# A change to a kernel

A Trainium2 kernel in raw Bass. Each change is traced through the code before it is run; then its result is given, and at the end why.

## The inputs

From the reference program:

~~~python
D_MODEL = 1024
BATCH = 1
SEQ = 512
DEPTH = 1
DEC_BATCH = 8
DEC_SEQ = 1
PAST_LEN = 2048
PAGE_SIZE = 128
H_A = 4
DK_A = 128
DV_A = 128
W_QK_A = H_A * DK_A
W_V_A = H_A * DV_A
C_CONV = 2 * W_QK_A + W_V_A
CONV_W = 4
CHUNK = 64
H_B = 8
HD_B = 64
W_B = H_B * HD_B
MOBA_BLOCK = 256
MOBA_TOPK = 3
Q_BLOCK = 64
ROPE_THETA = 500000.0
ROT_DIM = HD_B // 4
D_FF = 4 * D_MODEL
EPS = 1e-6
SPLIT_SIZES = (C_CONV, W_V_A, H_A, H_A, W_B, W_B, W_B, D_MODEL, D_MODEL)
N_IN = C_CONV + W_V_A + 2 * H_A + 3 * W_B + 2 * D_MODEL
F32 = jnp.float32
kernel_name = 'hybrid_gated_delta_moba_step'
_drawn_inputs = setup_inputs
def setup_inputs(seed: int = 0) -> dict:
    key = jax.random.key(seed)
    keys = jax.random.split(key, 20)
    n_pages = PAST_LEN // PAGE_SIZE
    n_pool = (DEC_BATCH * n_pages * 5) // 4
    def normal(k, shape, scale):
        return jax.random.normal(k, shape, F32) * scale
    def gain(k, shape):
        return 1.0 + normal(k, shape, 0.02)
    perm = jax.random.permutation(keys[4], n_pool)
    page_table = perm[:DEC_BATCH * n_pages].reshape(DEC_BATCH, n_pages).astype(jnp.int32)
    dt = jnp.exp(jax.random.uniform(keys[9], (DEPTH, H_A), F32, math.log(1e-3), math.log(1e-1)))
    return {
        'x_prompt': normal(keys[0], (BATCH, SEQ, D_MODEL), 1.0),
        'x_sample': normal(keys[1], (DEC_BATCH, DEC_SEQ, D_MODEL), 1.0),
        'cache_k': normal(keys[2], (DEPTH, n_pool, PAGE_SIZE, H_B, HD_B), 1.0),
        'cache_v': normal(keys[3], (DEPTH, n_pool, PAGE_SIZE, H_B, HD_B), 1.0),
        'page_table': page_table,
        'state_delta': normal(keys[5], (DEPTH, DEC_BATCH, H_A, DK_A, DV_A), 0.05),
        'state_conv': normal(keys[6], (DEPTH, DEC_BATCH, CONV_W - 1, C_CONV), 1.0),
        'norm1_w': gain(keys[7], (DEPTH, D_MODEL)),
        'w_in': normal(keys[8], (DEPTH, D_MODEL, N_IN), D_MODEL ** -0.5),
        'conv_w': normal(keys[10], (DEPTH, CONV_W, C_CONV), CONV_W ** -0.5),
        'a_log': jnp.log(jax.random.uniform(keys[11], (DEPTH, H_A), F32, 1.0, 16.0)),
        'dt_bias': dt + jnp.log(-jnp.expm1(-dt)),
        'delta_norm_w': gain(keys[12], (DEPTH, DV_A)),
        'w_proj_a': normal(keys[13], (DEPTH, W_V_A, D_MODEL), W_V_A ** -0.5),
        'w_proj_b': normal(keys[14], (DEPTH, W_B, D_MODEL), W_B ** -0.5),
        'w_out': normal(keys[15], (DEPTH, D_MODEL, D_MODEL), D_MODEL ** -0.5),
        'norm2_w': gain(keys[16], (DEPTH, D_MODEL)),
        'w_up': normal(keys[17], (DEPTH, D_MODEL, D_FF), D_MODEL ** -0.5),
        'w_down': normal(keys[18], (DEPTH, D_FF, D_MODEL), D_FF ** -0.5),
        'norm_f_w': gain(keys[19], (D_MODEL,)),
    }
def setup_inputs(seed=0):
    import zlib
    import numpy as np
    out = dict(_drawn_inputs(seed))
    spreads = {}
    factors = {'delta_norm_w': 65.478,
     'norm2_w': 9.353,
     'norm_f_w': 23.397,
     'cache_k': 4.447,
     'cache_v': 4.073}
    for name, (base, spread) in spreads.items():
        noise = np.random.default_rng([zlib.crc32(name.encode()), seed]).standard_normal(out[name].shape)
        drawn = base * np.exp(spread * noise) if base else spread * noise
        out[name] = jnp.asarray(drawn.astype(out[name].dtype))
    for name, factor in factors.items():
        out[name] = (out[name] * factor).astype(out[name].dtype)
    return out
~~~

## The kernel

This version passes the check below. Parts that the changes do not touch are left out, as marked.

~~~python
from contextlib import ExitStack
import numpy as np
import concourse.bass as bass
from concourse import mybir
ALU = mybir.AluOpType
ACT = mybir.ActivationFunctionType
AX = mybir.AxisListType
F32 = mybir.dt.float32
F32R = mybir.dt.float32r
I32 = mybir.dt.int32
U8 = mybir.dt.uint8
P = 128
DM = 1024
SEQ = 512
NS = 8
NT = SEQ + NS
KT = DM // P
PAST = 2048
PAGE = 128
NPAGE = PAST // PAGE
HA, DA = 4, 128
CC = 3 * HA * DA
CW = 4
HB, DB = 8, 64
WB = HB * DB
NBLK = 8
TOPK = 3
ROT = DB // 4
HALF = ROT // 2
DFF = 4 * DM
EPS = 1e-6
BIG = 1e30
CHUNK = 128
NCH = SEQ // CHUNK
NORM_AT, TURN_AT = 0, 2
NA = HB * SEQ // P
ATT_SCALE = DB ** -0.5
Q_SCALE = DA ** -0.5
C_Z, C_BA, C_Q, C_K, C_V, C_GA, C_GB = 1536, 2048, 2056, 2568, 3080, 3592, 4616
UNITS1 = ([("q", j, C_Q + P * j) for j in range(4)] + [("ba", 0, C_BA)]
          + [("k", j, C_K + P * j) for j in range(4)] + [("v", j, C_V + P * j) for j in range(4)]
          + [("c", j, P * j) for j in range(12)] + [("z", j, C_Z + P * j) for j in range(4)])
N1 = len(UNITS1)
U_GATE = N1
U_MERGE = U_GATE + 16
U_OUT = U_MERGE + 8
U_MLP = U_OUT + 8
NU = U_MLP + 64
K_ID, K_ONE, K_TRI, K_PAST, K_LT8, K_ROPE = 0, 128, 256, 384, 896, 960
K_PAGE = K_ROPE + 5 * ROT
K_PICK = K_PAGE + HB
K_N = K_PICK + 4
LEVELS = 7
TILES = (4, 0, 1, 2, 3)
SPLIT_ORDER = (0, 2, 1, 3, 4, 6, 5, 7)
STAGES = (["sums", "decays", "turn", "products", "start"]
          + [f"{part}{lv}" for lv in range(1, LEVELS) for part in ("left", "right")]
          + ["inverse_k", "new_v", "new_state", "normalise", "turn_out", "keep_out"])
LAG = 4
def delta_order():
    slots = [[(stage, c) for c in range(p, NCH, 2) for stage in STAGES] for p in range(2)]
    n = len(slots[0])
    order = []
    for i in range(n + LAG):
        if i < n:
            order.append(slots[0][i])
        if i >= LAG:
            order.append(slots[1][i - LAG])
    return order
GROUPS = NS * NPAGE // 2
ROUNDS = GROUPS // 2
U_C, U_Z, U_TURN = 13, 25, 7
S_ROWS = 98
NC12, NWOVEN = U_Z - U_C, N1 - U_C
# ... lines 75 to 81 stand in the diff
def delta_fill():
    fill = [[] for _ in range(len(delta_order()))]
    for i in range(GROUPS - KEYS_BEFORE):
        fill[i - (i >= 9)].append(("key", i))
    quarters = [0, 1, 1, 2, 2, 3, 3, 6, 8, 9, 10, 11, 13, 14, 16, 17, 18, 19, 20, 21, 36, 42, 43, 45, 46, 47, 48, 82, 83, 88, 89]
    for i, at in enumerate(quarters):
        fill[at].append(("gate", 5 + i))
    for name, at in (("sm_prep", 2), ("sm_bcast", 4), ("sm_bc", 4), ("sm_turn", 8), ("sm_delta", 9), ("sm_osq", 10), ("sm_osum", 12),
                     ("sm_oms", 13), ("sel_turn", 15), ("sel_red", 16), ("sel2_turn", 17), ("select", 18), ("bias", 20),
                     ("lg_bias", 21), ("lg_exp", 21), ("row_sums", 22), ("den", 25), ("den_out", 26), ("sm_oroot", 36), ("sm_on", 39),
                     ("sm_oh", 40), ("sm_onl", 41)):
        fill[at].append((name, 0))
    for u, at in ((3, 3), (4, 6), (5, 14), (6, 19), (7, 30), (8, 47), (9, 60)):
        fill[at].insert(0, ("low", u))
    for half in range(2):
        fill[5 + half].append(("sm_kv", half))
        fill[6 + half].append(("sm_rows", half))
    for k in range(3):
        fill[11 + k].append(("tail", k))
        fill[12 + k].append(("tail_out", k))
    for r in range(ROUNDS_DELTA):
        at = 24 + 13 * r // 5 + (r == 24)
        fill[at].append(("round", r))
        if r % 4 == 3:
            fill[at + 1].append(("mask", r // 4))
            if r == 15:
                fill[at + 2].append(("turn_values", 0))
    return fill
R_N1, R_N2, R_CW, R_DN, R_NF, R_N = 0, 8, 16, 64, 65, 73
def constants():
    i = np.arange(P)
    c = np.zeros((P, K_N), np.float32)
    c[:, K_ID:K_ID + P] = np.eye(P)
    c[:, K_ONE:K_ONE + P] = 1.0
    c[:, K_TRI:K_TRI + P] = i[:, None] <= i[None, :]
    c[:, K_PAST + SEQ - P:K_PAST + SEQ] = np.where(i[None, :] <= i[:, None], 0.0, -BIG)
    n = np.arange(8)
    c[:, K_LT8:K_LT8 + 64] = (n[None, :] < n[:, None]).reshape(1, 64)
    inv = np.exp(np.arange(HALF, dtype=np.float32) * np.float32(-2.0 * np.log(500000.0) / ROT))
    pos = np.full((5, P), PAST, np.float32)
    pos[:4] = np.arange(SEQ).reshape(4, P)
    ang = pos.T[:, :, None] * inv
    c[:, K_ROPE:K_PAGE] = np.concatenate([np.cos(ang), np.sin(ang)], -1).reshape(P, 5 * ROT)
    c[:, K_PAGE:K_PICK] = (i // 4 % HB)[:, None] == np.arange(HB)[None, :]
    c[:, K_PICK:] = ((i % 4) ^ (i // 32))[:, None] == np.arange(4)[None, :]
    m = np.zeros((P, LEVELS - 1, P), np.float32)
    for lv in range(LEVELS - 1):
        s = 1 << lv
        low = ((i[:, None] // s) % 2 == 1) & (i[None, :] // s == i[:, None] // s - 1)
        m[:, lv] = low.T if lv else low
    return c, m.reshape(P, (LEVELS - 1) * P)
class Link:
    def __init__(self, eng, sem):
        self.eng, self.sem, self.n = eng, sem, 0
    def __call__(self, ins):
        self.n = self.n + 1
        ins.then_inc(self.sem, 1)
        self.eng.wait_ge(self.sem, self.n)
def hybrid_step(nc, const_f, const_m, x_prompt, x_sample, cache_k, cache_v, page_table, state_delta, state_conv,
                norm1_w, w_in, conv_w, a_log, dt_bias, delta_norm_w, w_proj_a, w_proj_b, w_out, norm2_w,
                w_up, w_down, norm_f_w, y_prompt, y_sample, k_prompt, v_prompt, sd_prompt, sc_prompt,
                k_sample, v_sample, sd_sample, sc_sample):
    ht_dram = nc.dram_tensor("ht_dram", [P, KT, NT], F32, kind="Internal").ap()
    qb_dram = nc.dram_tensor("qb_dram", [NS, WB], F32, kind="Internal").ap()
    xp, xs = x_prompt[0], x_sample.rearrange("b s d -> (b s) d")
    ck = cache_k[0].rearrange("n l h d -> n l (h d)")
    cv = cache_v[0].rearrange("n l h d -> n l (h d)")
    with ExitStack() as ctx:
        pos = [16512]
        def at(name, shape, dt=F32, offset=None):
            size = int(np.prod(shape[1:])) * (1 if dt == U8 else 4)
            if offset is None:
                offset = pos[0]
                pos[0] += (size + 31) // 32 * 32
            return nc.alloc_sbuf_tensor_at(name, shape, dt, offset=offset)
        w_raw = at("w_raw", [P, 4, KT, P])
        split_at = pos[0]
        w_high = at("w_high", [P, 2, KT, P], F32R)
        w_low = at("w_low", [P, 2, KT, P], F32R)
        xh = at("xh", [P, KT, NT], F32R)
# ... lines 162 to 523 left out
        def _(g):
# ... lines 525 to 532 left out
                link(g.tensor_tensor(tmp[3], x1, sin, ALU.mult))
                link(g.tensor_tensor(x1, tmp[0], tmp[1], ALU.subtract))
                return g.tensor_tensor(x2, tmp[2], tmp[3], ALU.add)
            def rotate_keys():
                g.wait_ge(S["mt_out"], 8)
                g.wait_ge(S["rope_k"], 1)
                x = mtqk[:, :, WB:].rearrange("p t (h d) -> p t h d", d=DB)
                tmp = [rtmp[:, i].rearrange("p (t h d) -> p t h d", t=4, d=HALF) for i in range(2)]
                c4 = [bc(rope[:, 0:4, o:o + HALF].rearrange("p t (o d) -> p t o d", o=1), [P, 4, HB, HALF])
                      for o in (0, HALF)]
                rotate(x, c4[0], c4[1], [tmp[0][:, :, 0:8], tmp[0][:, :, 8:16], tmp[1][:, :, 0:8], tmp[1][:, :, 8:16]])\
                    .then_inc(S["rope_k"], 1)
            def rotate_new_key():
                g.wait_ge(S["mts_out"], 8)
                x = mts[:, WB:2 * WB].rearrange("b (h d) -> b h d", d=DB)
                cs = [bc(rope[0:NS, 4:5, o:o + HALF], [NS, HB, HALF]) for o in (0, HALF)]
                rotate(x, cs[0], cs[1], [t[0:NS, :].rearrange("b (h d) -> b h d", d=HALF) for t in (s1, s2, s3, s4)])\
                    .then_inc(S["rope_k"], 1)
                g.wait_ge(S["rope_k"], 3)
                g.tensor_tensor(otmp[:], mts[:, 0:WB], mts[:, WB:2 * WB], ALU.mult).then_inc(S["rope_k"], 1)
            def new_row_taps():
                g.wait_ge(unit_out, U_C + NC12)
                wcv = fw[:, R_CW:R_CW + 48].rearrange("p (i t) -> p t i", t=12)
                new = bc(wcv[:, :, 3:4], [P, 12, NS])
                link(g.tensor_tensor(cvs[:], tail[:, :, 3:], new, ALU.mult))
                for i in range(CW - 1):
                    link(g.tensor_tensor(xp4[:, :, :, i], xp4[:, :, :, i], bc(wcv[:, :, i:i + 1], [P, 12, NS]), ALU.mult))
                    ins = g.tensor_tensor(cvs[:], cvs[:], xp4[:, :, :, i], ALU.add)
                    if i < CW - 2:
                        link(ins)
                    else:
                        ins.then_inc(S["bd_out"], 1)
            def new_row_silu():
                g.wait_ge(*done("sm_tanh"))
                link(g.tensor_tensor(xp4[:, :, :, 0], xp4[:, :, :, 0], cvs[:], ALU.mult))
                g.tensor_tensor(cvs[:], cvs[:], xp4[:, :, :, 0], ALU.add).then_inc(S["bd_out"], 1)
            def new_row_factors():
                g.wait_ge(*done("sm_eg"))
                g.wait_ge(*done("gate_ready"))
                eye3 = bc(cf[0:NS, K_ID:K_ID + NS].rearrange("r (b o) -> r b o", o=1), [NS, NS, HA])
                g.tensor_tensor(bd64[:, 0:32].rearrange("r (b h) -> r b h", b=NS),
                                bc(eg8[:].rearrange("r (o h) -> r o h", o=1), [NS, NS, HA]), eye3, ALU.mult)\
                    .then_inc(S["bd_out"], 1)
                g.tensor_tensor(bd64[:, 32:64].rearrange("r (b h) -> r b h", b=NS),
                                bc(beta[0:NS, 4:5, :], [NS, NS, HA]), eye3, ALU.mult).then_inc(S["bd_out"], 1)
            def key_factors():
                g.wait_ge(*done("egc_out"))
                g.tensor_tensor(ckb[:], nbeta[:, 0:NCH], egc[:], ALU.mult).then_inc(S["bd_out"], 1)
            def upper_decays(c):
                p = c % 2
                g.wait_ge(S["dec_n"], c + 1)
                if c >= 2:
                    g.wait_ge(S["o_sums"], c - 1)
                g.tensor_tensor(qkt[:, p], An[:, p], bc(cf[:, K_TRI:K_TRI + P].rearrange("p (o t) -> p o t", o=1), [P, HA, P]),
                                ALU.mult).then_inc(S["dec_t"], 1)
            behind = {}
            taken = 0
            for u in range(U_C):
                behind[taken + 1] = u + (4 if u == U_C - 2 else 3)
                taken += keys_in_unit(u)
            for n in range(NA):
                if n and n % 2 == 0:
                    behind[taken + keys_in_step(n)] = U_C + 2 + n // 2
                taken += keys_in_step(n)
            behind[KEYS_BEFORE] = U_GATE + 2
            ahead_of_step = [sum(keys_in_unit(u) for u in range(U_C))]
            for n in range(NA):
                ahead_of_step.append(ahead_of_step[-1] + keys_in_step(n))
            low_at = {ahead_of_step[HB * c + 12]: c for c in range(3)}
            for b in range(NS):
                for r in range(8):
                    if b * 8 + r in low_at:
                        c = low_at[b * 8 + r]
                        g.wait_ge(S["onb_h_out"], c + 1)
                        g.tensor_tensor(onb_l[:, :, c * P:(c + 1) * P], by_pair(att_n[:]),
                                        onb_h[:, :, c * P:(c + 1) * P].bitcast(F32), ALU.subtract).then_inc(S["onb_l_out"], 1)
                    if b * 8 + r == 0:
                        g.wait_ge(S["rope_k"], 1)
                    if b * 8 + r == 6:
                        rotate_keys()
# ... lines 613 to 623 stand in the diff
                        upper_decays((b * 8 + r - KEYS_BEFORE) // 9)
                    if b * 8 + r in behind:
                        g.wait_ge(S_lo, behind[b * 8 + r])
                    g.wait_ge(kv_landed[r % 4], b * 64 + 32 * (r // 4 + 1))
                    g.tensor_tensor(ring[:, r % 4], ring[:, r % 4], bc(qb[:, b:b + 1, :], [P, 2, WB]), ALU.mult)\
                        .then_inc(S["k_prod"], 1)
            def by_head(ap):
                return ap.rearrange("p (h d) -> p h d", h=HA)
            def wide(ap):
                return bc(ap.rearrange("p (h o) -> p h o", o=1), [P, HA, DA])
            for stage, c in delta_order():
                if stage == "decays" and c >= 2:
                    upper_decays(c)
                if stage == "turn":
                    q, k, vv = (by_head(tm[:, c, i * 512:(i + 1) * 512]) for i in range(3))
                    if c == 0:
                        g.wait_ge(*done("gate_ready"))
                        g.wait_ge(S["tm_out"], 12)
                    g.tensor_tensor(vv, vv, wide(beta[:, c]), ALU.mult).then_inc(S["v_scaled"], 1)
                    g.wait_ge(S["q_turned"], c + 1)
                    g.wait_ge(S["qg_scaled"], c + 1)
                    g.wait_ge(S["k_scaled"], c + 1)
                    g.wait_ge(S["gl_out"], c + 1)
                    link(g.tensor_tensor(q, k, wide(glx[:, c, HA:]), ALU.mult))
                    g.wait_ge(S["ktr_turned"], c + 1)
                    g.wait_ge(S["bd_out"], 5)
                    g.tensor_tensor(k, k, wide(ckb[:, c]), ALU.mult).then_inc(S["k_ready"], 1)
                    if c < 2:
                        q, k = (by_head(tm[:, c + 2, i * 512:(i + 1) * 512]) for i in range(2))
                        g.wait_ge(S["q_scaled"], c + 2)
                        g.tensor_tensor(q, q, wide(qks[:, c + 2, 0:HA]), ALU.mult).then_inc(S["q_scaled"], 1)
                        g.wait_ge(S["k_scaled"], c + 2)
                        g.tensor_tensor(k, k, wide(qks[:, c + 2, HA:]), ALU.mult).then_inc(S["k_scaled"], 1)
            g.wait_ge(unit_done, U_MLP + 2)
            g.wait_ge(st_landed, 16 * 8)
            for i in range(8):
                if i == 4:
                    g.wait_ge(unit_done, U_MLP + 9)
                part = slice(4 * i, 4 * i + 4)
                outer = dbc[:].rearrange("p e n -> p n e")[:, part]
                g.tensor_tensor(state[:, part], state[:, part],
                                bc(sbc[:, part].rearrange("p (n o) -> p n o", o=1), [P, HA, DA]), ALU.mult)
                link(g.tensor_tensor(outer, outer, bc(kq[:, part, 0:1], [P, HA, DA]), ALU.mult))
                g.tensor_tensor(state[:, part], state[:, part], outer, ALU.add).then_inc(S["sd_out"], 1)
        @block.scalar
        def _(act):
            A = act.activation
            link = Link(act, a_own)
            act.dma_start(wr[R_N1:R_N1 + 8, :], norm1_w[0].rearrange("(t p) -> t p", p=P)).then_inc(wr_landed, 16)
            act.dma_start(wr[R_N2:R_N2 + 8, :], norm2_w[0].rearrange("(t p) -> t p", p=P)).then_inc(wr_landed, 16)
            act.dma_start(wr[R_CW:R_CW + 48, :], conv_w[0].rearrange("i (t p) -> (i t) p", p=P)).then_inc(wr_landed, 16)
            act.dma_start(wr[R_DN:R_DN + 1, :], delta_norm_w).then_inc(wr_landed, 16)
            act.dma_start(wr[R_NF:R_NF + 8, :], norm_f_w.rearrange("(t p) -> t p", p=P)).then_inc(wr_landed, 16)
            act.wait_ge(S["eps_set"], 1)
            A(s1[:, 0:1], eps[:], ACT.Sqrt)
            for i, t in enumerate(TILES):
                n = P if t < 4 else NS
                act.wait_ge(x_landed[t], 16)
                A(junk[0:n, :], xin[0:n, t, :], ACT.Square, scale=DM ** -0.5, accum_out=ss[0:n, t:t + 1])\
                    .then_inc(S["x_squares"], 1)
                act.wait_ge(S["x_squares"], i + 1)
                A(rstd[0:n, t:t + 1], ss[0:n, t:t + 1], ACT.Sqrt, bias=eps[0:n]).then_inc(S["x_roots"], 1)
            act.wait_ge(S["xn_ready"], 1)
            A(xh[:, :, SEQ:NT], xn[:, 0, 0:KT * NS].rearrange("p (k b) -> p k b", k=KT), ACT.Copy)\
                .then_inc(S["xh_out"], 1)
            split_high(act, 0)
            for half in range(2):
                act.wait_ge(S["y_turned"], 3 + 2 * half)
                for i, k in enumerate(SPLIT_ORDER):
                    act.wait_ge(S["xl_out"], KT * half + max(i, 1))
                    A(token_half(xh[:, k], half), turned_half(k, half), ACT.Copy,
                      scale=fw[:, R_N1 + k:R_N1 + k + 1]).then_inc(S["xh_out"], 1)
            split_high(act, 1)
            def kept_raw(i):
                t, part = divmod(i, 2)
                n = P if t < 4 else NS
                act.wait_ge(S["ht_turned"], i + 1)
                A(ht[:, 4 * part:4 * part + 4, t * P:t * P + n],
                  bank(7).rearrange("p (k c) -> p k c", k=4)[:, :, 0:n], ACT.Copy).then_inc(S["ht_out"], 1)
            def turned_out(m):
# ... lines 704 to 2082 left out
~~~

## The check

Each version is built for the chip and then run in the instruction-level simulator with its race detector on. The run must end, and the outputs must be finite and agree with the reference within bounds. A version can fail by a data race, a semaphore race, a deadlock, NaN or inf, wrong values, a read of memory that it has not written, or a refusal by the build. The simulator fills memory that was never written with NaN and refuses most reads of bytes that still belong to an earlier tile.

## Change 1, to the kernel above

~~~diff
--- before.py
+++ after.py
@@ -75,7 +75,7 @@
 def keys_in_unit(u):
     return 2 if 7 <= u < 12 else 0
 def keys_in_step(n):
-    return 2 if n % 8 == 5 or n >= 24 and n % 2 else 1
+    return 2 if n % 4 == 1 or n >= 24 and n % 2 else 1
 KEYS_BEFORE = sum(keys_in_unit(u) for u in range(U_C)) + sum(keys_in_step(n) for n in range(NA))
 ROUNDS_DELTA = 26
 GATES_DELTA = 9
@@ -613,11 +613,11 @@
                     if b * 8 + r == 8:
                         g.wait_ge(qb_rest, 16)
                         rotate_new_key()
-                    if b * 8 + r == 38:
+                    if b * 8 + r == 41:
                         new_row_taps()
-                    if b * 8 + r == 41:
+                    if b * 8 + r == 44:
                         new_row_silu()
-                    if b * 8 + r == 43:
+                    if b * 8 + r == 46:
                         new_row_factors()
                         key_factors()
                     if b * 8 + r in (KEYS_BEFORE + 4, KEYS_BEFORE + 9):
~~~

### Trace

1. Hunk 1 alters `keys_in_step`: the test `n % 8 == 5` becomes `n % 4 == 1`. This moves `KEYS_BEFORE`, `delta_fill`, `behind`, `ahead_of_step`, `low_at` and the `upper_decays` positions. Hunk 2 moves `new_row_taps` 38→41, `new_row_silu` 41→44 and `new_row_factors`/`key_factors` 43→46 on the GpSimd queue. These touch `cvs`, `xp4`, `bd64`, `ckb`, and `S["bd_out"]`. No tensor, bank or shape changes.

2. Counts. `NA` = 8·512/128 = 32, and units 7..11 give 10 groups. Before, the double steps were {5,13,21,25,27,29,31}, so 39 groups and `KEYS_BEFORE` = 49. After, they are {1,5,9,13,17,21,25,27,29,31}, so 42 groups and `KEYS_BEFORE` = 52. `GROUPS` is 64, leaving 12 instead of 15 for the delta phase. 10+42+12 = 64, so every group keeps one slot.

3. Does `delta_fill` still place them legally? `fill[i - (i >= 9)]` puts i = 0..8 at 0..8 and 9, 10, 11 at 8, 9, 10. The last key was formerly at 13. `sel_turn` is at 15 and `sel_red` at 16, so all scores are scheduled earlier than before relative to selection. No index goes negative or past the list.

4. Does the moved work keep its place against the attention steps? Starting from 10, `ahead_of_step[25]` was 10+25+3 = 38 and is now 10+25+6 = 41. `[27]` was 41 and is 44. `[28]` was 43 and is 46. Each literal in hunk 2 is thus the first group of the same step as before. `new_row_taps` waits `unit_out` for `U_C + NC12` = 13+12 = 25 and precedes group 41, used in step 25, just as group 38 was. A hang would need the units up to 24 to depend on group 41; the step alignment leaves that relation unchanged. `done("sm_tanh")`, `done("sm_eg")` and `done("gate_ready")` keep their step relation by the same counts, though their definitions are left out.

5. `low_at` uses `ahead_of_step[8c+12]`: formerly 23, 32, 43, now 25, 35, 46. All are distinct. At 46 the `onb_l` subtraction precedes `new_row_factors`, as it did at 43. Its wait `S["onb_h_out"]` ≥ c+1 stays attached to steps 12, 20, 28.

6. Can `behind` block a group that the producer of `S_lo` needs first? Units give keys 1, 3, 5, 7, 9, 11, all unchanged (the last two both wait 15). For n = 2, taken = 10+1+2 = 13 and `behind[14]` = 16; formerly `behind[13]` = 16. Group 14 is the first of step 3 in the new count, 13 was in the old. For n = 16, taken = 10+16+4 = 30, `behind[31]` = 23, first of step 17. For n = 30, `ahead_of_step[31]` = 50, `behind[50]` = 30. Then `behind[52]` = 29+2 = 31 does not overwrite it. Even steps still hold one key, and as the index is `taken + keys_in_step(n)`, each wait always sits one step past the step it names. The values grow monotonically and no cycle is formed by the printed lines.

7. `upper_decays` at `KEYS_BEFORE` + 4 and + 9 falls on 56 and 61, both under 64; (4)//9 = 0 and (9)//9 = 1. Against delta order, keys 4 and 9 remain at fill slots 4 and 8, with `decays` 0 and 1 at order positions 1 and 7. The wait `S["dec_n"]` ≥ c+1 therefore keeps its relation to the consumer's key. After it come groups 62 and 63, then the `turn` work.

8. `ring` reuse: does an earlier product overwrite a slot in use? Each product waits `kv_landed[r % 4]` for `b * 64 + 32 * (r // 4 + 1)`, by group number, not step. Group 11 (b=1, r=3) waits 96 in slot 3; group 63 waits 512. The load side is left out, but these counts do not depend on the step.

9. `bd_out` order: taps, silu, two factors, `key_factors` give increments 1..5 on one queue in unchanged order, and `g.wait_ge(S["bd_out"], 5)` in `turn` still follows. `xp4` and `cvs` chains keep their `link` waits, and `new_row_silu` keeps `sm_tanh` between them. The Trainium skill's GPSIMD page warns that consecutive Pool instructions are no barrier across cores; these operands stay on the same partitions.

10. The riskiest point is a hang from a literal out of step with the new counts. Step 4 closes it: 41, 44 and 46 match `ahead_of_step[25]`, `[27]`, `[28]`. A residual risk is a hard-coded group number in left-out engine code. The forecast is a pass.

Verdict before the run: it passes the check (chance of passing: 84 in 100).

### Result

The version passed the check. It also gave the right result on a Trainium2 chip.

## Why change 1 passed

A near version deadlocked:

~~~text
DeadlockException: Deadlock detected!
simulate(): machine quiescent with 18 timeline(s) still parked — deadlock:
  Core 0: ACT waits for DVE, DVE waits for PL, PL waits for ACT.
  The program has branches, so an instruction said to be still to come may never run.
  Core 0: ACT is stuck at I-3561 (EventSemaphore, just before kernel.py:787): att_max (Sem159) is 27 and must be >= 28. DVE I-13045 (ISA, kernel.py:1184) would add 1, but comes 5 instructions after I-4890, where DVE is stuck; 4 more instructions would add to it.
[cut]
~~~

From that version to this one:

~~~diff
--- before.py
+++ after.py
@@ -614,9 +614,9 @@
                         g.wait_ge(qb_rest, 16)
                         rotate_new_key()
-                    if b * 8 + r == 38:
+                    if b * 8 + r == 41:
                         new_row_taps()
-                    if b * 8 + r == 41:
+                    if b * 8 + r == 44:
                         new_row_silu()
-                    if b * 8 + r == 43:
+                    if b * 8 + r == 46:
                         new_row_factors()
                         key_factors()
~~~

The fragile spot is the pairing of hunk 1 with the literals of hunk 2. New double steps lift the groups ahead of step 25, 27 and 28 from 38, 41, 43 to 41, 44, 46, and `if b * 8 + r == 41:`, `== 44:` and `== 46:` follow exactly. `new_row_taps`, `new_row_silu` and the two factor calls therefore keep their places among the attention steps.

The near version kept 38, 41 and 43. Under the new counts these are the first groups of steps 22, 25 and 26, so Pool met its waits three, two and two steps early. The message shows the ring: ACT waits for DVE (`att_max` 27, needs 28), DVE for PL, PL for ACT. Pool issues key products in order, so a wait parked ahead of group 41 or 43 withholds all later `k_prod` increments. PL's stuck line is cut; likely it is a `done(...)` wait in `new_row_silu` or `new_row_factors`, with ACT's signal coming after its `att_max` wait.

The deciding rule, from code and message: an in-order wait must not precede work that its own producer needs. The Trainium skill names unsatisfiable semaphore waits as a hang cause. This version's chip run was also right; the near version on a chip is not run.

The trace in hindsight. The forecast was right. Step 4 decided it: 10+25+6 = 41, 10+27+7 = 44 and 10+28+8 = 46 recount correctly. Step 10 named a literal out of step as the main risk, and the near version's deadlock bears that out.

Step 7 is false in "After it come groups 62 and 63": `upper_decays` is called before the multiply of group 61, so 61, 62 and 63 follow.

The totals in step 2, `low_at` in step 5, `behind` in step 6 and `kv_landed` in step 8 recount correctly. Step 4 leaned on left-out `done` definitions, step 8 on the unseen load side, and step 10 left open a hard-coded group number elsewhere. The pass settles those doubts for the simulator, and the chip run for the result there.

To carry over. When a change alters a per-step count that positions work on an in-order queue, recompute every literal group number that places a wait on that queue, and check that it still falls at the same step.
